# A change to a kernel

A Trainium2 kernel in Tile for eight cores. Each change is traced through the code before it is run; then its result is given, and at the end why.

## The inputs

From the reference program:

~~~python
D_MODEL = 1024
BATCH = 1
SEQ = 1024
DEPTH = 1
DEC_BATCH = 1
DEC_SEQ = 1024
PAST_LEN = 128
HEAD_DIM = 64
A_GROUPS = ((128, 1), (512, 4), (2048, 16))
A_HEADS_PER_GROUP = 4
A_HEADS = A_HEADS_PER_GROUP * len(A_GROUPS)
A_WIDTH = A_HEADS * HEAD_DIM
A_OUT = A_HEADS_PER_GROUP * HEAD_DIM
A_QBLOCK = 64
B_HEADS = 8
B_WIDTH = B_HEADS * HEAD_DIM
GRID_W = 64
NA_ROWS = 8
NA_COLS = 16
NA_QROWS = 8
NA_QCOLS = 16
ROPE_THETA = 500000.0
ROPE_DIMS = HEAD_DIM // 4
D_FF = 4 * D_MODEL
IN_COLS = 3 * A_WIDTH + 3 * B_WIDTH + 2 * D_MODEL
LN_EPS = 1e-5
DEEPNORM_ALPHA = (2.0 * DEPTH) ** 0.25
DEEPNORM_BETA = (8.0 * DEPTH) ** -0.25
NEG_INF = -1e30
kernel_name = "hybrid_dilated_neighbourhood_encoder"
_drawn_inputs = setup_float32
def setup_float32(seed: int = 0) -> dict:
    key = jax.random.key(0)
    ks = jax.random.split(key, 16)
    def nrm(k, shape, scale):
        return jax.random.normal(k, shape, jnp.float32) * scale
    return {
        'x_prompt': nrm(ks[0], (BATCH, SEQ, D_MODEL), 1.0),
        'x_sample': nrm(ks[1], (DEC_BATCH, DEC_SEQ, D_MODEL), 1.0),
        'w_in': nrm(ks[2], (DEPTH, D_MODEL, IN_COLS), D_MODEL ** -0.5),
        'b_gate': nrm(ks[3], (DEPTH, 2, D_MODEL), 0.1),
        'w_branch_a': nrm(ks[4], (DEPTH, A_OUT, D_MODEL), A_OUT ** -0.5),
        'w_branch_b': nrm(ks[5], (DEPTH, B_WIDTH, D_MODEL), B_WIDTH ** -0.5),
        'w_out': nrm(ks[6], (DEPTH, D_MODEL, D_MODEL), DEEPNORM_BETA * D_MODEL ** -0.5),
        'rel_pos_bias': nrm(ks[7], (DEPTH, B_HEADS, 2 * NA_ROWS - 1, 2 * NA_COLS - 1), 0.1),
        'ln1_g': 1.0 + nrm(ks[8], (DEPTH, D_MODEL), 0.02),
        'ln1_b': nrm(ks[9], (DEPTH, D_MODEL), 0.02),
        'w_ff1': nrm(ks[10], (DEPTH, D_MODEL, D_FF), D_MODEL ** -0.5),
        'b_ff1': nrm(ks[11], (DEPTH, D_FF), 0.02),
        'w_ff2': nrm(ks[12], (DEPTH, D_FF, D_MODEL), DEEPNORM_BETA * D_FF ** -0.5),
        'b_ff2': nrm(ks[13], (DEPTH, D_MODEL), 0.02),
        'ln2_g': 1.0 + nrm(ks[14], (DEPTH, D_MODEL), 0.02),
        'ln2_b': nrm(ks[15], (DEPTH, D_MODEL), 0.02),
    }
def setup_float32(seed=0):
    import zlib
    import numpy as np
    out = dict(_drawn_inputs(seed))
    spreads = {}
    factors = {'b_gate': 25.655,
     'rel_pos_bias': 8.0,
     'ln1_g': 7.681,
     'ln1_b': 7.326,
     'b_ff1': 19.572,
     'b_ff2': 120.487,
     'ln2_g': 24.19,
     'ln2_b': 23.892}
    for name, (base, spread) in spreads.items():
        noise = np.random.default_rng([zlib.crc32(name.encode()), seed]).standard_normal(out[name].shape)
        drawn = base * np.exp(spread * noise) if base else spread * noise
        out[name] = jnp.asarray(drawn.astype(out[name].dtype))
    for name, factor in factors.items():
        out[name] = (out[name] * factor).astype(out[name].dtype)
    return out
def setup_inputs():
    return {k: jnp.asarray(v).astype(jnp.bfloat16) for k, v in setup_float32(0).items()}
~~~

## The kernel

This version passes the check below.

~~~python
import numpy as np
import concourse.bass as bass
from concourse import mybir
from concourse.kernels.custom_comms.operand import get_peer_info
from concourse.libnrt import PhysicalAddress, logical_to_physical_core_id
BF = mybir.dt.bfloat16
F32 = mybir.dt.float32
ACT = mybir.ActivationFunctionType
ALU = mybir.AluOpType
NEG = -1e30
ALPHA = 2.0 ** 0.25
EPS = 1e-5
RG = [list(range(8))]
PW = 48
FA = 102
def input_shard_spec():
    return {}
def _np_bf16(a):
    import ml_dtypes
    return np.ascontiguousarray(np.asarray(a, dtype=np.float32).astype(ml_dtypes.bfloat16))
CCOLS = [(0, 23), (8, 31), (24, 31), (40, 24)]
CLO = [8, 0, 0, 0]
def _consts():
    half = 8
    inv = 500000.0 ** (-np.arange(half, dtype=np.float64) / half)
    ang = np.arange(1024, dtype=np.float64)[None, :] * inv[:, None]
    C = np.concatenate([np.cos(ang), np.cos(ang)], 0)
    S = np.concatenate([-np.sin(ang), np.sin(ang)], 0)
    rope = np.concatenate([C, S], 1)
    ident = np.eye(128)
    R = np.zeros((128, 128))
    for b in (0, 64):
        for i in range(8):
            R[b + i + 8, b + i] = 1
            R[b + i, b + i + 8] = 1
    p = np.arange(128)[:, None]
    kk = np.arange(256)[None, :]
    m0 = np.where(np.abs(kk - 64 - p) <= 64, 0, NEG)
    m1a = np.where(np.abs(kk - p) <= 64, 0, NEG)
    m1b = np.where(np.abs(kk - 128 - p) <= 64, 0, NEG)
    k1 = np.arange(128)[None, :]
    m2 = np.where((k1 % 2) == (p % 2), 0, NEG)
    small = np.concatenate([ident, R, m0, m1a, m1b, m2, ident[::-1]], 1)
    mb = []
    for Rr in range(2):
        for Cc in range(4):
            r = 8 * Rr + p // 16
            c = 16 * Cc + p % 16
            c0, n = CCOLS[Cc]
            kr = (4 * Rr + np.arange(12))[None, :, None]
            kc = (c0 + np.arange(n))[None, None, :]
            wr = np.clip(r - 4, 0, 8)[:, :, None]
            wc = np.clip(c - 8, 0, 48)[:, :, None]
            ok = (kr >= wr) & (kr < wr + 8) & (kc >= wc) & (kc < wc + 16)
            mb.append(np.where(ok, 0, NEG).reshape(128, -1))
    maskb = np.concatenate(mb, 1)
    return _np_bf16(rope), _np_bf16(small), _np_bf16(maskb)
def kernel(tc, ins, outs):
    nc = tc.nc
    rope_c, small_c, maskb_c = _consts()
    rope_d = nc.inline_tensor(rope_c, name="rope_c")
    small_d = nc.inline_tensor(small_c, name="small_c")
    maskb_d = nc.inline_tensor(maskb_c, name="maskb_c")
    TB = maskb_c.shape[1]
    win = ins["w_in"][0].rearrange("(k p) f -> p k f", p=128)
    stgA = nc.dram_tensor("stgA", [1024, FA], F32)
    stgB = nc.dram_tensor("stgB", [1024, 128], BF)
    vbd = nc.dram_tensor("vbd", [1024, 192], BF)
    rpbd = nc.dram_tensor("rpbd", [2, 24 * PW], BF)
    from contextlib import ExitStack
    es = ExitStack()
    with es:
        P = es.enter_context(tc.tile_pool(name="persist", bufs=1))
        PS = es.enter_context(tc.tile_pool(name="ps", bufs=1, space=bass.MemoryType.PSUM))
        def ps_mm(shape, dt=F32):
            return PS.tile(shape, dt, tag="mm", name="mm", bufs=3)
        def ps_s(shape, dt=F32):
            return PS.tile(shape, dt, tag="s", name="s", bufs=2)
        def ps_t(shape, dt=BF):
            return PS.tile(shape, dt, tag="t", name="t", bufs=3)
        def ps_v(shape, dt=F32):
            return PS.tile(shape, dt, tag="t", name="t", bufs=3)
        small = P.tile([128, 1280], BF, name="small")
        xown = P.tile([128, 2, 1024], BF, name="xown")
        vecs = P.tile([128, 64], F32, name="vecs")
        hb = P.tile([128, 16], F32, name="hb")
        halfc = P.tile([128, 1], F32, name="halfc")
        nc.gpsimd.memset(halfc[:], -0.5)
        x1T = P.tile([128, 8, 256], BF, name="x1T")
        ident = small[:, 0:128]
        Rm = small[:, 128:256]
        m0 = small[:, 256:512]
        m1 = [small[:, 512:768], small[:, 768:1024]]
        m2 = small[:, 1024:1152]
        J = small[:, 1152:1280]
        M = es.enter_context(tc.tile_pool(name="mid", bufs=1))
        KB = 1024
        wout = M.tile([128, 8, 1024], BF, name="wout", offset=0)
        mergedT = M.tile([128, 8, 256], BF, name="mergedT", offset=16 * KB)
        wbr = M.tile([128, 6, 1024], BF, name="wbr", offset=20 * KB)
        attnT = M.tile([128, 6, 256], BF, name="attnT", offset=32 * KB)
        sg = M.tile([128, 8, 512], BF, name="sg", offset=35 * KB)
        E = ExitStack()
        EP = E.enter_context(tc.tile_pool(name="early", bufs=1))
        WX = E.enter_context(tc.tile_pool(name="wgx", bufs=1))
        E1 = ExitStack()
        EA = E1.enter_context(tc.tile_pool(name="early1", bufs=1, side="right"))
        xT = EA.tile([128, 8, 1024], BF, name="xT")
        wqkv = EA.tile([128, 8, 960], BF, name="wqkv")
        rope = EA.tile([128, 2048], BF, name="rope")
        maskb = EA.tile([128, TB], BF, name="maskb")
        Eb = EA.tile([128, 2, 16 * PW], BF, name="Eb")
        Er = EA.tile([128, 2, 16 * PW], BF, name="Er")
        rp = EA.tile([2, 24, PW], BF, name="rp")
        vBn = EA.tile([128, 8, 192], BF, name="vBn")
        xoT = EP.tile([128, 8, 256], BF, name="xoT")
        Tb = EP.tile([128, 2, TB], BF, name="Tb")
        vecr = EP.tile([64, 128], BF, name="vecr")
        q01 = EP.tile([128, 1024], BF, name="q01")
        kz = [EP.tile([128, 1024], BF, tag=f"u{g}", name=f"kz{g}", bufs=1) for g in range(2)]
        q2 = EP.tile([128, 1024], BF, name="q2")
        k2 = EP.tile([128, 1024], BF, name="k2")
        qB = EP.tile([128, 1024], BF, name="qB")
        kBz = [EP.tile([128, 1024], BF, name=f"kBz{h}") for h in range(2)]
        nc.gpsimd.memset(kz[0][64:128, :], 0.0)
        nc.gpsimd.memset(kz[1][0:64, :], 0.0)
        nc.gpsimd.memset(q2[64:128, :], 0.0)
        nc.gpsimd.memset(k2[64:128, :], 0.0)
        nc.gpsimd.memset(kBz[0][64:128, :], 0.0)
        nc.gpsimd.memset(kBz[1][0:64, :], 0.0)
        vg0 = EP.tile([128, 9, 64], BF, name="vg0")
        vg1 = EP.tile([128, 8, 64], BF, name="vg1")
        vg2 = EP.tile([128, 8, 64], BF, name="vg2")
        vB = [EP.tile([128, 128], BF, name=f"vB{i}") for i in range(16)]
        oA = [EP.tile([128, 8, 34], F32, name=f"oA{g}") for g in range(3)]
        oB = EP.tile([128, 8, 128], BF, name="oB")
        got = {}
        def et(shape, dt, tag, bufs=2):
            return EP.tile(shape, dt, tag=tag, name=tag, bufs=bufs)
        es.enter_context(tc.manual_schedule(engines={mybir.EngineType.SP, mybir.EngineType.PE, mybir.EngineType.DVE, mybir.EngineType.Activation}))
        nc.vector.memset(rope[:, 0:1024], 1.0)
        nc.vector.memset(rope[:, 1024:2048], 0.0)
        nc.scalar.dma_start(small[:, 0:256], small_d[:, 0:256])
        pid = nc.partition_id()
        for p0 in (0, 64):
            nc.scalar.dma_start(rope[p0:p0 + 16, :], rope_d[:, :])
        j = pid % 4
        nc.vector.memset(rp[:], 0.0)
        nc.gpsimd.dma_start(rp[:, 4:19, 8:39], ins["rel_pos_bias"][0, bass.ds(j * 2, 2), :, :])
        nc.gpsimd.dma_start(rpbd[:, :], rp[:].rearrange("h a b -> h (a b)"))
        def ldx(*bounds):
            with tc.If(pid < 4) as br:
                for lo, hi in zip(bounds, bounds[1:]):
                    nc.sync.dma_start_transpose(out=xT[:, :, lo:hi], in_=ins["x_prompt"][0, lo:hi, :])
            with br.Else():
                for lo, hi in zip(bounds, bounds[1:]):
                    nc.sync.dma_start_transpose(out=xT[:, :, lo:hi], in_=ins["x_sample"][0, lo:hi, :])
        def ldq(a, off, n, step, w, eng=nc.sync):
            for i in range(n):
                eng.dma_start(wqkv[:, :, a + i * w:a + (i + 1) * w], win[:, :, bass.ds(j * w + off + i * step, w)])
        if True:
            ldq(0, 0, 2, 256, 64)
            ldx(0, 256)
            ldq(128, 768, 2, 256, 64)
            ldx(256, 512)
            ldq(256, 512, 2, 768, 64)
            ldx(512, 768, 1024)
            ldq(640, 1536, 3, 256, 64)
            nc.sync.dma_start(small[:, 256:1280], small_d[:, 256:1280])
            ldq(384, 2304, 2, 512, 128)
            ldq(832, 3328, 1, 512, 128)
            for s, nm in enumerate(("x_prompt", "x_sample")):
                nc.sync.dma_start_transpose(out=xoT[:, :, s * 128:(s + 1) * 128], in_=ins[nm][0, bass.ds(pid * 128, 128), :])
            nc.sync.dma_start(xown[:, 0, :], ins["x_prompt"][0, bass.ds(pid * 128, 128), :])
            nc.sync.dma_start(xown[:, 1, :], ins["x_sample"][0, bass.ds(pid * 128, 128), :])
            nc.sync.dma_start(vecr[0:16, :], ins["b_gate"][0].rearrange("g (k p) -> (g k) p", p=128))
            nc.sync.dma_start(vecr[16:24, :], ins["ln1_g"][0].rearrange("(k p) -> k p", p=128))
            nc.sync.dma_start(vecr[24:32, :], ins["ln1_b"][0].rearrange("(k p) -> k p", p=128))
            nc.sync.dma_start(vecr[32:64, :], ins["b_ff1"][0].rearrange("(k p) -> k p", p=128))
            nc.sync.dma_start(maskb[:], maskb_d[:, :])
            for h in range(2):
                src = bass.AP(rpbd, h * 24 * PW, [[PW, 8], [1, 16], [1, 16 * PW]])
                nc.sync.dma_start(Er[:, h, :], src)
            wg = [WX.tile([128, 2048], BF, name=f"wg{k}", offset=k * 4 * KB) for k in range(8)]
            def ldg(*ks):
                for k in ks:
                    nc.sync.dma_start(wg[k][:], win[:, k, 3840:5888])
            ldg(0, 1, 2)
        def proj1(hf, jobs, parts=1):
            w = 512 // parts
            pss = [ps_mm([128, 512]) for _ in jobs]
            for c in range(parts):
                for ps, (a, evac) in zip(pss, jobs):
                    for k in range(8):
                        nc.tensor.matmul(ps[:, c * w:(c + 1) * w], wqkv[:, k, a:a + 128], xT[:, k, hf * 512 + c * w:hf * 512 + (c + 1) * w],
                                         start=(k == 0), stop=(k == 7))
                        if k == 4:
                            flush()
                    if c == parts - 1:
                        evac(ps, hf)
        pend = []
        exchanged = []
        def flush():
            while pend:
                pend.pop(0)[1]()
        SWAP = list(range(8, 16)) + list(range(8)) + list(range(16, 32))
        def rope_evac(dsts):
            def f(ps, hf):
                sl = slice(hf * 512, (hf + 1) * 512)
                raw = EA.tile([128, 512], BF, tag="raw", name="raw", bufs=2)
                nc.scalar.copy(raw[:], ps[:])
                rot = EA.tile([128, 512], BF, tag="t2", name="t2", bufs=1)
                t1 = EA.tile([128, 512], BF, tag="t1", name="t1", bufs=1)
                def both():
                    nc.vector.tensor_mul(rot[:], rot[:], rope[:, 1024 + hf * 512:1024 + (hf + 1) * 512])
                def put(p0, n, dst, d0):
                    nc.vector.tensor_add(dst[d0:d0 + n, sl], t1[p0:p0 + n, :], rot[p0:p0 + n, :])
                work = [lambda: nc.vector.stream_shuffle(rot[:], raw[:], SWAP),
                        lambda: nc.vector.tensor_mul(t1[:], raw[:], rope[:, hf * 512:(hf + 1) * 512]), both]
                work += [lambda d=d: put(*d) for d in dsts]
                for i, w in enumerate(work):
                    pend.append([-4 * i, w])
            return f
        def kB_evac(ps, hf):
            hs = slice(hf * 512, (hf + 1) * 512)
            nc.scalar.copy(kBz[0][0:64, hs], ps[0:64, :])
            nc.scalar.copy(kBz[1][64:128, hs], ps[64:128, :])
        ev01 = [(0, rope_evac([(0, 128, q01, 0)])), (128, rope_evac([(0, 64, kz[0], 0), (64, 64, kz[1], 64)])),
                (256, rope_evac([(0, 64, q2, 0), (64, 64, k2, 0)]))]
        proj1(0, ev01[0:2], 2)
        proj1(0, ev01[2:3])
        proj1(1, ev01[0:1], 2)
        proj1(1, ev01[1:2])
        def vchunk(ps_ap, lhs, a, n):
            for k in range(8):
                nc.tensor.matmul(ps_ap, lhs(k), wqkv[:, k, a:a + n], start=(k == 0), stop=(k == 7))
        psv = ps_mm([128, 8, 64])
        for i in range(1, 8):
            o = 64 + 128 * (i - 1)
            vchunk(psv[:, i, :], lambda k: xT[:, k, o:o + 128], 640, 64)
            if i == 4:
                flush()
        nc.scalar.copy(vg0[:, 1:8, :], psv[:, 1:8, :])
        psv = ps_mm([64, 2, 64])
        for i, o in ((0, 0), (1, 960)):
            vchunk(psv[:, i, :], lambda k: xT[:, k, o:o + 64], 640, 64)
        nc.scalar.copy(vg0[0:64, 0:9:8, :], psv[:])
        def f_v(dst, view, a):
            psv = ps_mm([128, 8, 64])
            for i in range(8):
                for k in range(8):
                    nc.tensor.matmul(psv[:, i, :], view(i, k), wqkv[:, k, a:a + 64], start=(k == 0), stop=(k == 7))
                    if k % 4 == 3:
                        yield 140
            nc.vector.tensor_copy(dst[:], psv[:])
        def f_proj(a, evac, side=None, hfs=(0, 1)):
            for hf in hfs:
                ps = ps_mm([128, 512])
                for k in range(8):
                    nc.tensor.matmul(ps[:], wqkv[:, k, a:a + 128], xT[:, k, hf * 512:(hf + 1) * 512],
                                     start=(k == 0), stop=(k == 7))
                    yield 263
                    if side is not None and k % 4 == 3:
                        next(side, None)
                        yield 200
                evac(ps, hf)
        def q_evac(ps, hf):
            for Cc in range(4):
                nc.scalar.copy(qB[:, (hf * 4 + Cc) * 128:(hf * 4 + Cc + 1) * 128].rearrange("p (r c) -> p r c", c=16),
                               ps[:].rearrange("p (r c) -> p r c", c=64)[:, :, 16 * Cc:16 * Cc + 16])
        def f_vB():
            for t2 in range(4):
                psv = ps_mm([128, 2, 192])
                for t in range(2):
                    for k in range(8):
                        nc.tensor.matmul(psv[:, t, :], xT[:, k, (t2 * 2 + t) * 128:(t2 * 2 + t + 1) * 128],
                                         wqkv[:, k, 768:960], start=(k == 0), stop=(k == 7))
                        if k % 4 == 3:
                            yield 400
                nc.vector.tensor_copy(vBn[:, t2 * 2:t2 * 2 + 2, :], psv[:])
            nc.sync.dma_start(vbd[:, :].rearrange("(t p) f -> p t f", p=128), vBn[:])
            ldg(3)
            nc.sync.dma_start(vg2[:], vbd[:, 0:64].rearrange("(m r) f -> m r f", r=8))
            ldg(4, 5)
            for half in range(4):
                for Cc in range(4):
                    c0, n = CCOLS[Cc]
                    eng = nc.sync if Cc % 2 else nc.gpsimd
                    eng.dma_start(vB[half * 4 + Cc][0:4 * n, :],
                                      vbd[:, :].rearrange("(r c) f -> r c f", c=64)[4 * half:4 * half + 4, c0:c0 + n, 64:192])
            ldg(6, 7)
            nc.sync.dma_start(wbr[:, 0:2, :], ins["w_branch_a"][0].rearrange("(k p) f -> p k f", p=128))
            nc.sync.dma_start(wbr[:, 2:6, :], ins["w_branch_b"][0].rearrange("(k p) f -> p k f", p=128))
        offs = {}
        off = 0
        for Rr in range(2):
            for Cc in range(4):
                offs[(Rr, Cc)] = off
                off += 12 * CCOLS[Cc][1]
        def f_bias():
            for h in range(2):
                for q in range(2):
                    ps = ps_mm([128, 8 * PW])
                    nc.tensor.matmul(ps[:], J, Er[:, h, q * 8 * PW:(q + 1) * 8 * PW], start=True, stop=True)
                    nc.scalar.mul(Eb[:, h, q * 8 * PW:(q + 1) * 8 * PW], ps[:], 8.0)
                    yield
            for Rr in range(2):
                for Cc in range(4):
                    c0, n = CCOLS[Cc]
                    off = offs[(Rr, Cc)]
                    for h in range(2):
                        ev = Eb[:, h, :].rearrange("p (a b) -> p a b", b=PW)
                        ev = ev[:, 4 - 4 * Rr:16 - 4 * Rr, CLO[Cc]:CLO[Cc] + n]
                        nc.gpsimd.tensor_add(Tb[:, h, off:off + 12 * n].rearrange("p (a b) -> p a b", b=n), ev,
                                             maskb[:, off:off + 12 * n].rearrange("p (a b) -> p a b", b=n))
        tg = [EP.tile([128, 8, 64], BF, name=f"tg{g}") for g in range(3)]
        def combine():
            rA = got["A"]
            st = rA[:].bitcast(BF).rearrange("p r (g f) -> p r g f", f=68)
            stf = rA[:].rearrange("p r (g f) -> p r g f", f=34)
            cf = EP.tile([128, 8, 3], F32, name="cf")
            mm_ = EP.tile([128, 8], F32, name="mmx")
            nc.vector.tensor_copy(cf[:], stf[:, :, :, 32])
            nc.vector.tensor_reduce(mm_[:], cf[:], mybir.AxisListType.X, ALU.min)
            nc.vector.tensor_sub(cf[:], mm_[:].unsqueeze(2).to_broadcast([128, 8, 3]), cf[:])
            nc.scalar.activation(cf[:], cf[:], ACT.Exp)
            dn = EP.tile([128, 8, 3], F32, name="dn")
            nc.vector.tensor_mul(dn[:], cf[:], stf[:, :, :, 33])
            ds_ = EP.tile([128, 8], F32, name="ds_")
            nc.vector.tensor_reduce(ds_[:], dn[:], mybir.AxisListType.X, ALU.add)
            nc.vector.reciprocal(ds_[:], ds_[:])
            nc.vector.tensor_mul(cf[:], cf[:], ds_[:].unsqueeze(2).to_broadcast([128, 8, 3]))
            for g in range(3):
                nc.vector.tensor_mul(tg[g][:], st[:, :, g, 0:64], cf[:, :, g].unsqueeze(2).to_broadcast([128, 8, 64]))
            nc.vector.tensor_add(tg[0][:], tg[0][:], tg[1][:])
            nc.vector.tensor_add(tg[0][:], tg[0][:], tg[2][:])
        def transposes_A():
            for s in range(2):
                pt = ps_s([128, 2, 128], BF)
                for k in range(2):
                    nc.tensor.transpose(pt[:, k, :], tg[0][:, 4 * s + 2 * k:4 * s + 2 * k + 2, :].rearrange("p a b -> p (a b)"), ident)
                nc.scalar.copy(attnT[:, 0:2, s * 128:(s + 1) * 128], pt[:])
        def transposes_B():
            rB = got["B"]
            for s in range(2):
                pt = ps_t([128, 4, 128], BF)
                for k in range(4):
                    got["trB"] = nc.tensor.transpose(pt[:, k, :], rB[:, 4 * s + k, :], ident).ins.name
                nc.vector.tensor_copy(attnT[:, 2:6, s * 128:(s + 1) * 128], pt[:])
        def f_xo():
            pvv = ps_t([128, 64], BF)
            nc.tensor.transpose(pvv[:], vecr[:], ident[0:64, 0:64])
            nc.vector.tensor_copy(vecs[:], pvv[:])
            nc.vector.tensor_scalar(hb[:], vecs[:, 0:16], 0.5, None, ALU.mult)
            yield 70
        def f_gates():
            for f in range(8):
                if f == 7:
                    transposes_A()
                ps = ps_mm([128, 512])
                th = et([128, 512], BF, "thm", 2)
                for g in range(2):
                    if f == 7 and g == 1:
                        assert exchanged
                        transposes_B()
                    for k in range(8):
                        nc.tensor.matmul(ps[:, g * 256:(g + 1) * 256], wg[k][:, g * 1024 + f * 128:g * 1024 + (f + 1) * 128],
                                         xoT[:, k, :], start=(k == 0), stop=(k == 7))
                        if k % 2 == 1:
                            yield 270
                def tanh(f=f, ps=ps, th=th):
                    for g in range(2):
                        nc.scalar.activation(th[:, g * 256:(g + 1) * 256], ps[:, g * 256:(g + 1) * 256], ACT.Tanh,
                                             bias=hb[:, g * 8 + f:g * 8 + f + 1], scale=0.5)
                pend.append([1, tanh])
                pend.append([-8, lambda f=f, th=th: nc.vector.tensor_scalar(sg[:, f, :], th[:], 0.5, 0.5, ALU.mult, ALU.add)])
                if f == 4:
                    combine()
        bias = f_bias()
        fillers = [
            ("vg1", f_v(vg1, lambda i, k: xT[:, k, :].rearrange("p (s r) -> p r s", r=4)[:, i // 2, 128 * (i % 2):128 * (i % 2) + 128], 704)),
            ("qk2", f_proj(256, ev01[2][1], None, (1,))),
            ("vB", f_vB()),
            ("xo", f_xo()),
            ("qB", f_proj(384, q_evac, bias)),
            ("kB", f_proj(512, kB_evac, bias)),
            ("gates", f_gates()),
        ]
        done = set()
        credit = [0.0]
        def step():
            name, gen = fillers[0]
            try:
                c = next(gen)
                for p in pend:
                    p[0] += 1
                for p in [p for p in pend if p[0] > 3]:
                    pend.remove(p)
                    p[1]()
                return c
            except StopIteration:
                done.add(name)
                fillers.pop(0)
                return 0
        def fill(ns):
            credit[0] += ns
            while fillers and credit[0] > 0:
                credit[0] -= step()
        def require(*names):
            if all(n in done for n in names):
                return
            while not all(n in done for n in names):
                step()
            flush()
        def block(q, k, mask, nk, chunks, fin, den, alt=False):
            c = {}
            def s1():
                ps = ps_s([128, nk])
                nc.tensor.matmul(ps[:], q(), k(), start=True, stop=True)
                st = ps
                negm = et([128, 1], F32, "negm", 4)[:, 0:1] if den is None else den[0]
                nc.vector.tensor_tensor_reduce(out=st[:, 0:nk], in0=ps[:], in1=mask, scale=-0.125, scalar=3e38,
                                               op0=ALU.add, op1=ALU.min, accum_out=negm)
                pb = et([128, 384], BF, "pb", 3)
                d = et([128, 1], F32, "den", 4)[:, 0:1] if den is None else den[1]
                nc.scalar.activation(pb[:, 0:nk], st[:, 0:nk], ACT.Exp, scale=-1.0, bias=negm, accum_out=d)
                c["pb"], c["d"] = pb, d
            def s2():
                pb = c["pb"]
                pt = ps_t([128, 3, 128], BF)
                ptb = et([128, 3, 128], BF, "ptb", 3)
                cpy = nc.scalar.copy if alt else nc.vector.tensor_copy
                o = 0
                for ci, (n, v) in enumerate(chunks):
                    nc.tensor.transpose(pt[0:n, ci, :], pb[:, o:o + n], ident)
                    o += n
                if all(ch[0] == chunks[0][0] for ch in chunks):
                    n = chunks[0][0]
                    cpy(ptb[0:n, 0:len(chunks), :], pt[0:n, 0:len(chunks), :])
                else:
                    for ci, (n, v) in enumerate(chunks):
                        cpy(ptb[0:n, ci, :], pt[0:n, ci, :])
                c["ptb"] = ptb
            def s3():
                pv = ps_v([128, 64])
                for ci, (n, v) in enumerate(chunks):
                    nc.tensor.matmul(pv[:], c["ptb"][0:n, ci, :], v, start=(ci == 0), stop=(ci == len(chunks) - 1))
                fin(pv, c["d"])
            return s1, s2, s3
        def finA(g, i):
            def f(pv, d):
                nc.scalar.copy(oA[g][:, i, 0:32].bitcast(BF), pv[:])
                if i == 7:
                    if g == 0:
                        nc.gpsimd.dma_start(stAv[0].rearrange("(b p) f -> p b f", p=128), oA[0][:])
                    elif g == 1:
                        for h in range(2):
                            nc.sync.dma_start(stAv[1][512 * h:512 * h + 512, :].rearrange("(p r) f -> p r f", r=4),
                                                oA[1][:].rearrange("p (r h) f -> p h r f", h=2)[:, h])
                    else:
                        nc.sync.dma_start(stAv[2].rearrange("(p i) f -> p i f", i=8), oA[2][:])
                        exchange_A()
            return f
        def exchange_A():
            rA = got["A"] = EP.tile([128, 8, FA], F32, tag="u0", name="rA", bufs=1)
            with tc.collective(replica_groups=RG, shared_outs=[rA[:]], sems=1) as cc:
                (recv,) = cc.sems
                inc = cc.remote_dma_broadcast_einops(rA[:], stgA[:, :], remote_sem=recv, rearrange="R (S p) f -> S p R f")
                cc.wait_inc(recv, inc, acquire=[rA[:]])
        def stA(g, i):
            return (oA[g][:, i, 32:33], oA[g][:, i, 33:34])
        def finB(i, h):
            def f(pv, d):
                rc = et([128, 1], F32, "rc", 4)
                nc.vector.reciprocal(rc[:], d)
                if h == 0:
                    nc.scalar.mul(oB[:, i, 0:64], pv[:], rc[:, 0:1])
                else:
                    nc.vector.tensor_scalar(oB[:, i, 64:128], pv[:], rc[:, 0:1], None, ALU.mult)
                if h == 1:
                    Rr, Cc = i // 4, i % 4
                    dst = stgB[:, :].rearrange("(r c) f -> r c f", c=64)[8 * Rr:8 * Rr + 8, 16 * Cc:16 * Cc + 16, :]
                    nc.sync.dma_start(dst, oB[:, i, :])
            return f
        stAv = [stgA[:, g * 34:(g + 1) * 34] for g in range(3)]
        q1v = q01[:].rearrange("p (s r) -> p r s", r=4)
        k1v = kz[1][:].rearrange("p (s r) -> p r s", r=4)
        q2v = q2[:].rearrange("p (m r) -> p r m", r=8)
        k2v = k2[:].rearrange("p (m r) -> p r m", r=8)
        qBv = qB[:].rearrange("p (b q) -> p b q", q=128)
        kBv = [kBz[h][:].rearrange("p (r c) -> p r c", c=64) for h in range(2)]
        jobs = []
        for i in range(8):
            lo, hi = max(0, 128 * i - 64), min(1024, 128 * i + 192)
            ch = [(64 if c in (0, 8) else 128, vg0[0:64 if c in (0, 8) else 128, c, :]) for c in (i, i + 1)]
            mo = lo - (128 * i - 64)
            jobs.append(((), block(lambda i=i: q01[:, 128 * i:128 * i + 128], lambda lo=lo, hi=hi: kz[0][:, lo:hi],
                                   m0[:, mo:mo + hi - lo], hi - lo, ch, finA(0, i), stA(0, i)), 800))
        for i in range(8):
            r, h = i // 2, i % 2
            jobs.append((("vg1",), block(lambda r=r, h=h: q1v[:, r, 128 * h:128 * h + 128], lambda r=r: k1v[:, r, :], m1[h], 256,
                                         [(128, vg1[:, 2 * r, :]), (128, vg1[:, 2 * r + 1, :])], finA(1, i), stA(1, i)), 800))
        for i in range(8):
            jobs.append((("vB", "qk2"), block(lambda i=i: q2v[:, i, :], lambda i=i: k2v[:, i, :], m2, 128,
                                               [(128, vg2[:, i, :])], finA(2, i), stA(2, i)), 800))
        for Rr in range(2):
            for Cc in range(4):
                c0, n = CCOLS[Cc]
                i = Rr * 4 + Cc
                for h in range(2):
                    o = offs[(Rr, Cc)]
                    ch = [(4 * n, vB[(Rr + a) * 4 + Cc][0:4 * n, 64 * h:64 * h + 64]) for a in range(3)]
                    jobs.append((("vB", "qB", "kB", "xo"),
                                 block(lambda h=h, i=i: qBv[:, i, :],
                                       lambda h=h, Rr=Rr, c0=c0, n=n: kBv[h][:, 4 * Rr:4 * Rr + 12, c0:c0 + n],
                                       Tb[:, h, o:o + 12 * n], 12 * n, ch, finB(i, h), None, alt=False), 430))
        def ldf(k, h, eng):
            return eng.dma_start(wff1[k][:, h * 2048:(h + 1) * 2048], ins["w_ff1"][0, k * 128:(k + 1) * 128, h * 2048:(h + 1) * 2048])
        e1_open = True
        N = len(jobs)
        for i in range(N + 3):
            w = jobs[min(i, N - 1)][2]
            if i < N:
                require(*jobs[i][0])
                if i >= 24 and e1_open:
                    e1_open = False
                    for _ in range(4):
                        step()
                    E1.close()
                    F1C = ExitStack()
                    F1 = F1C.enter_context(tc.tile_pool(name="ff1", bufs=1, side="right", reuse_waits="tile"))
                    wff1 = [F1.tile([128, 4096], BF, name=f"wff1_{k}") for k in range(8)]
                if i in (31, 34):
                    h = slice(0, 4) if i == 31 else slice(4, 8)
                    nc.scalar.dma_start(wout[:, h, :], ins["w_out"][0].rearrange("(k p) f -> p k f", p=128)[:, h, :])
                jobs[i][1][0]()
            fill(w / 2)
            if 0 <= i - 2 < N:
                jobs[i - 2][1][1]()
            fill(w / 2)
            if 0 <= i - 3 < N:
                jobs[i - 3][1][2]()
        rB = got["B"] = EP.tile([128, 8, 128], BF, tag="u1", name="rB", bufs=1)
        with tc.collective(replica_groups=RG, shared_outs=[rB[:]], sems=1) as cc:
            (recv,) = cc.sems
            inc = cc.remote_dma_broadcast_einops(rB[:], stgB[:, :], remote_sem=recv, rearrange="R (S p) f -> S p R f")
            cc.wait_inc(recv, inc, acquire=[rB[:]])
        exchanged.append(True)
        require("gates")
        flush()
        for h in range(2):
            for k in range(8):
                d = ldf(k, h, nc.sync)
                if h == 0 and k == 0:
                    tc.add_manual_dep(d.ins, got["trB"], mybir.DependencyInfo(mybir.DependencyClass.Sync, mybir.DependencyReason.DATA),
                                      reason="the exchange goes first")
        tms = [P.tile([128, 256], BF, name=f"tm{i}") for i in range(2)]
        tms += [M.tile([128, 256], BF, name=f"tm{2 + i}", offset=43 * KB + 512 * i) for i in range(2)]
        def branch(s, f):
            ps = (ps_mm if f % 2 else ps_s)([128, 256])
            fs = slice(f * 128, (f + 1) * 128)
            ts = slice(s * 128, (s + 1) * 128)
            for k in range(2):
                nc.tensor.matmul(ps[:, 0:128], wbr[:, k, fs], attnT[:, k, ts], start=(k == 0), stop=(k == 1))
            for k in range(2, 6):
                nc.tensor.matmul(ps[:, 128:256], wbr[:, k, fs], attnT[:, k, ts], start=(k == 2), stop=(k == 5))
            tm = tms[(8 * s + f) % 4]
            nc.vector.tensor_mul(tm[:].rearrange("p (g t) -> p g t", g=2), ps[:].rearrange("p (g t) -> p g t", g=2),
                                 sg[:, f, :].rearrange("p (g s t) -> p s g t", g=2, s=2)[:, s])
            nc.gpsimd.tensor_add(mergedT[:, f, ts], tm[:, 0:128], tm[:, 128:256])
        for f in range(8):
            branch(0, f)
        for f in range(4):
            branch(1, f)
        E.close()
        L = es.enter_context(tc.tile_pool(name="late", bufs=1, reuse_waits="tile"))
        wff2 = [L.tile([128, 4, 1024], BF, name=f"wff2_{k}") for k in range(8)]
        gb = L.tile([128, 5, 1024], BF, name="gb")
        z = [L.tile([128, 1024], F32, name=f"z{s}") for s in range(2)]
        xh = [L.tile([128, 1024], BF, name=f"xh{s}") for s in range(2)]
        def lt(shape, dt, tag, bufs=2):
            return L.tile(shape, dt, tag=tag, name=tag, bufs=bufs)
        for q in range(8):
            nc.sync.dma_start(wff2[q][:], ins["w_ff2"][0, q * 512:(q + 1) * 512, :].rearrange("(k p) f -> p k f", p=128))
        for i, nm in enumerate(["ln1_g", "ln1_b", "b_ff2", "ln2_g", "ln2_b"]):
            nc.sync.dma_start(gb[:, i, :], ins[nm][0:1, :].to_broadcast([128, 1024]))
        def ln_part(stt, zt, h):
            nc.vector.bn_stats(stt[:, h, :], zt[:, h * 512:(h + 1) * 512])
        def ln_stats(stt):
            mv = lt([128, 2], F32, "mv")
            nc.vector.bn_aggr(mv[:], stt[:].rearrange("p a b -> p (a b)"))
            rs = lt([128, 1], F32, "rs")
            nc.vector.tensor_scalar(rs[:], mv[:, 1:2], EPS, None, ALU.add)
            nc.gpsimd.tensor_tensor(rs[:], rs[:], halfc[:], ALU.pow)
            return mv, rs
        stts = [lt([128, 2, 6], F32, f"stt{s}", 1) for s in range(2)]
        lnv = {}
        def wo(s, h, mid=None):
            ps = ps_mm([128, 512])
            hs = slice(h * 512, (h + 1) * 512)
            for k in range(8):
                nc.tensor.matmul(ps[:], mergedT[:, k, s * 128:(s + 1) * 128], wout[:, k, hs], start=(k == 0), stop=(k == 7))
                if k == 4 and mid is not None:
                    mid()
            nc.vector.scalar_tensor_tensor(z[s][:, hs], xown[:, s, hs], ALPHA, ps[:], ALU.mult, ALU.add)
            ln_part(stts[s], z[s], h)
            if h == 1:
                lnv[s] = ln_stats(stts[s])
        def norm(s):
            mv, rs = lnv[s]
            nc.vector.tensor_scalar(xh[s][:], z[s][:], mv[:, 0:1], rs[:, 0:1], ALU.subtract, ALU.mult)
        def x1t(s):
            pts = [ps_t([128, 4, 128], BF) for _ in range(2)]
            for k in range(8):
                nc.tensor.transpose(pts[k % 2][:, k // 2, :], xh[s][:, k * 128:(k + 1) * 128], ident)
            for k in range(8):
                pk = pts[k % 2][:, k // 2, :]
                if k % 2:
                    nc.scalar.activation(x1T[:, k, s * 128:(s + 1) * 128], pk, ACT.Identity, bias=vecs[:, 24 + k:25 + k], scale=vecs[:, 16 + k:17 + k])
                else:
                    nc.vector.tensor_scalar(x1T[:, k, s * 128:(s + 1) * 128], pk, vecs[:, 16 + k:17 + k], vecs[:, 24 + k:25 + k], ALU.mult, ALU.add)
        def ff1(f, t0, n):
            ps = ps_mm([128, n])
            for k in range(8):
                nc.tensor.matmul(ps[:], wff1[k][:, f * 128:(f + 1) * 128], x1T[:, k, t0:t0 + n], start=(k == 0), stop=(k == 7))
            rl = lt([128, 256], BF, "rl", 3)
            nc.scalar.activation(rl[:, 0:n], ps[:], ACT.Relu, bias=vecs[:, 32 + f:33 + f])
            (nc.gpsimd if n == 128 and t0 == 0 else nc.vector).tensor_mul(hidT[:, f, t0:t0 + n], rl[:, 0:n], rl[:, 0:n])
        wo(0, 0)
        for f in range(4, 8):
            branch(1, f)
        wo(0, 1)
        norm(0)
        wo(1, 0)
        wo(1, 1, lambda: x1t(0))
        hidT = M.tile([128, 32, 256], BF, name="hidT", offset=20 * KB)
        xr = [M.tile([128, 1024], F32, name=f"xr{s}", offset=(36 + 4 * s) * KB) for s in range(2)]
        NF = 12
        norm(1)
        for f in range(NF):
            if f == NF - 2:
                x1t(1)
            ff1(f, 0, 128)
        for f in range(NF):
            ff1(f, 128, 128)
        for f in range(NF, 32):
            ff1(f, 0, 256)
        nc.vector.scalar_tensor_tensor(gb[:, 1, :], gb[:, 1, :], ALPHA, gb[:, 2, :], ALU.mult, ALU.add)
        for s in range(2):
            nc.gpsimd.tensor_mul(xr[s][:], xh[s][:], gb[:, 0, :])
            nc.vector.scalar_tensor_tensor(xr[s][:], xr[s][:], ALPHA, gb[:, 1, :], ALU.mult, ALU.add)
        F1C.close()
        GP = es.enter_context(tc.tile_pool(name="gat", bufs=1, side="right", reuse_waits="tile"))
        gat = [GP.tile([128, 8, 1024], BF, name=f"gat{s}") for s in range(2)]
        CH = [slice(q * 256, (q + 1) * 256) for q in range(4)]
        stq = [lt([128, 6, 6], F32, "stq0", 1)] * 2
        with tc.collective(replica_groups=RG, shared_outs=[gat[0][:], gat[1][:]], sems=8) as cc:
            for s in range(2):
                for c0, n in ((0, 512), (512, 384), (896, 128)):
                    ps = ps_mm([128, n])
                    for f in range(32):
                        nc.tensor.matmul(ps[:], hidT[:, f, s * 128:(s + 1) * 128], wff2[f // 4][:, f % 4, c0:c0 + n], start=(f == 0), stop=(f == 31))
                    nc.vector.tensor_add(z[s][:, c0:c0 + n], ps[:], xr[s][:, c0:c0 + n])
                    w = 256 if c0 == 0 else 128
                    for q in range(n // w):
                        nc.vector.bn_stats(stq[s][:, (q if c0 == 0 else c0 // 128 - 2 + q), :], z[s][:, c0 + q * w:c0 + (q + 1) * w])
                mv, rs = ln_stats(stq[s])
                def gain(hs):
                    nc.vector.scalar_tensor_tensor(z[s][:, hs], z[s][:, hs], mv[:, 0:1], gb[:, 3, hs], ALU.subtract, ALU.mult)
                gain(CH[0])
                gain(CH[1])
                for h, hs in enumerate(CH):
                    if h > 1:
                        gain(hs)
                    nc.vector.scalar_tensor_tensor(xh[s][:, hs], z[s][:, hs], rs[:, 0:1], gb[:, 4, hs], ALU.mult, ALU.add)
                    recv = cc.sems[4 * s + h]
                    for arm in tc.SwitchCoreId([mybir.EngineType.Pool], n=128):
                        rank = arm.logical % 8
                        base = arm.logical - rank
                        phys = [PhysicalAddress.from_phys(logical_to_physical_core_id(base + r, 0)) for r in range(8)]
                        peer = [get_peer_info(phys[r], phys[0]) for r in range(8)]
                        if rank == 0:
                            if s == 0 and h == 0:
                                cc.wait_entry_barrier(synchronizes=[])
                            cc.wait_inc(recv, sum(bin(peer[r].peer_dma_mask).count("1") for r in range(1, 8)), acquire=[gat[s][:, :, hs]])
                        else:
                            cc.remote_dma(gat[s][:, rank, hs], xh[s][:, hs], remote_sem=recv, pid=peer[rank].peer_pid,
                                          routing_id=peer[rank].peer_routing_id, dma_engine_mask=peer[rank].peer_dma_mask)
                for h in range(2):
                    nc.scalar.dma_start(outs[s][0, 0:128, h * 512:(h + 1) * 512], xh[s][:, h * 512:(h + 1) * 512], cond=pid < 1)
                for h, hs in enumerate(CH):
                    nc.sync.dma_start(outs[s][0, 128:1024, hs].rearrange("(r p) f -> p r f", p=128), gat[s][:, 1:8, hs], cond=pid < 1)
~~~

## The check

Each version is built for the chip and then run in the instruction-level simulator with its race detector on. The run must end, and the outputs must be finite and agree with the reference within bounds. A version can fail by a data race, a semaphore race, a deadlock, NaN or inf, wrong values, a read of memory that it has not written, or a refusal by the build. The simulator fills memory that was never written with NaN and refuses most reads of bytes that still belong to an earlier tile. Tile gives a tile its slot at its first write; tiles of one tag take their slots in the order in which the code first writes them, while other ready work may be reordered; a deadlock over slots is found when the kernel is built. The race detector takes semaphore waits and drains, with what follows from them, as order. Queue order serves between TensorE's matmuls and transposes, except in the row-tile case below; on another engine it does not order a compute instruction's write after an earlier compute instruction's read, whatever the distance. It also counts as data races, when nothing orders them, two engines on one PSUM bank and 32-partition quadrant, reads included; two matmuls from different row tiles of one tiling mode into one bank and quadrant; and two Pool instructions in which different Q7 cores both read or both write the same 16 partitions, the cores being counted from each operand's start partition. A wait on an engine's compute instruction covers its earlier compute instructions. Most reads of SBUF or PSUM bytes last written under another tensor's name are refused, padding included.

## Change 1, to the kernel above

~~~diff
--- before.py
+++ after.py
@@ -185,7 +185,7 @@
             def ldg(*ks):
                 for k in ks:
                     nc.sync.dma_start(wg[k][:], win[:, k, 3840:5888])
-            ldg(0, 1, 2)
+            ldg(0)
         def proj1(hf, jobs, parts=1):
             w = 512 // parts
             pss = [ps_mm([128, 512]) for _ in jobs]
@@ -279,16 +279,16 @@
                             yield 400
                 nc.vector.tensor_copy(vBn[:, t2 * 2:t2 * 2 + 2, :], psv[:])
             nc.sync.dma_start(vbd[:, :].rearrange("(t p) f -> p t f", p=128), vBn[:])
-            ldg(3)
+            ldg(1, 2)
             nc.sync.dma_start(vg2[:], vbd[:, 0:64].rearrange("(m r) f -> m r f", r=8))
-            ldg(4, 5)
+            ldg(3, 4)
             for half in range(4):
                 for Cc in range(4):
                     c0, n = CCOLS[Cc]
                     eng = nc.sync if Cc % 2 else nc.gpsimd
                     eng.dma_start(vB[half * 4 + Cc][0:4 * n, :],
                                       vbd[:, :].rearrange("(r c) f -> r c f", c=64)[4 * half:4 * half + 4, c0:c0 + n, 64:192])
-            ldg(6, 7)
+            ldg(5, 6, 7)
             nc.sync.dma_start(wbr[:, 0:2, :], ins["w_branch_a"][0].rearrange("(k p) f -> p k f", p=128))
             nc.sync.dma_start(wbr[:, 2:6, :], ins["w_branch_b"][0].rearrange("(k p) f -> p k f", p=128))
         offs = {}
@@ -378,15 +378,16 @@
                     combine()
         bias = f_bias()
         fillers = [
+            ("vB", f_vB()),
             ("vg1", f_v(vg1, lambda i, k: xT[:, k, :].rearrange("p (s r) -> p r s", r=4)[:, i // 2, 128 * (i % 2):128 * (i % 2) + 128], 704)),
             ("qk2", f_proj(256, ev01[2][1], None, (1,))),
-            ("vB", f_vB()),
             ("xo", f_xo()),
             ("qB", f_proj(384, q_evac, bias)),
             ("kB", f_proj(512, kB_evac, bias)),
             ("gates", f_gates()),
         ]
         done = set()
+        seen = set()
         credit = [0.0]
         def step():
             name, gen = fillers[0]
@@ -407,8 +408,9 @@
             while fillers and credit[0] > 0:
                 credit[0] -= step()
         def require(*names):
-            if all(n in done for n in names):
+            if all(n in seen for n in names):
                 return
+            seen.update(names)
             while not all(n in done for n in names):
                 step()
             flush()
~~~

### Trace

1. Hunks in order.
- `ldg(0)` replaces `ldg(0, 1, 2)` in the first SP sequence: tiles `wg0..wg2`.
- In `f_vB`, `ldg(1, 2)`, `ldg(3, 4)`, `ldg(5, 6, 7)` replace `ldg(3)`, `ldg(4, 5)`, `ldg(6, 7)`, around the `vbd` round trip.
- `("vB", f_vB())` becomes the first filler; it touches `vBn`, `vbd`, `vg2`, `vB`, `wbr` and PSUM tag `mm`.
- A set `seen` is added; `require` returns early on `seen`, not `done`.

2. Is each `wg[k]` still loaded exactly once? The calls cover 0; 1, 2; 3, 4; 5, 6, 7: eight tiles, each 4 KB at its own `offset=k * 4 * KB`. The reader is `wg[k][:, ...]` in `f_gates`, the last filler. `step` drains fillers strictly from the front, so the loads are traced before that reader. Closed.

3. Does `f_vB` running first read anything not yet traced? It reads all 1024 columns of `xT` and `wqkv[:, k, 768:960]`. `ldq(640, 1536, 3, 256, 64)` writes columns 640:832 and `ldq(832, 3328, 1, 512, 128)` writes 832:960, both traced before any filler. PE may wait longer for the second, but those SP loads need nothing from PE. Closed.

4. The loop by hand. Each of jobs 0..7 gives 2 × 400 ns of credit; `f_vB` yields 4 × 2 × 2 = 16 times at 400, so i=0..7 consume exactly those 16 yields. At i=8, `require("vg1")` takes the 17th `next`: last `tensor_copy` to `vBn`, write of `vbd`, then the loads. It then runs the whole of `vg1` and flushes. Job 8's `s3`, which reads `vg1`, comes later. Could SP block in a cycle? The `vbd` write waits for DVE copies already traced; `vg2` waits for that write. The later SP stores of `oA[1]`, `oA[2]` and `oB` stand behind loads that need none of them. No cycle.

5. i=8..15 give 6400 ns. `qk2` costs 8 × 263 = 2104, `xo` 70, leaving about 4226 for `qB`, whose total is 16 × 263 + 4 × 200 = 5008. So `qk2` is in `done` before i=16. Its evac queues five items with counts 0, -4, -8, -12, -16; the last, the add into `k2`, needs 20 increments. The `next` that ends `qk2` adds none; `xo` adds one and `qB` about seventeen.

6. Could job 16 then read `k2` before that add is traced? With a test on `done`, `require("vB", "qk2")` would return at once, leaving the add pending. The new test is on `seen`, which holds only `vg1`, so the call adds both names, finds its loop already satisfied and reaches `flush()`. The add precedes `jobs[16]`'s `s1`. This suspicion closes on `flush()`.

7. Can `seen` give a false return? Names enter just before a loop that ends only when all are done, and nothing re-enters `require` inside it. `("vB", "qB", "kB", "xo")` and `gates` each have a first call with an unseen name. Closed.

8. Scratch: `raw` has two slots, `t2` and `t1` one each. Earlier evacuations were flushed in `proj1` or at `i == 4` of the `vg0` loop, so the previous users are traced before `qk2` writes. The `qk2` items end by i=16, before `E1.close()` at i=24. No released tile is touched.

9. i=16..23 give another 6400 against about 782 left of `qB` and 5008 of `kB`: `gates` starts at about i=23 with two or three steps. The bias side generator gets four `next` calls from `qB`; the first from `kB` issues the `Tb` adds, so `Eb` and `maskb` are used before E1 closes. `thm` is first taken before `E1.close()`, as the four explicit `step()` calls also arrange.

10. Does the earlier `gates` meet `combine()` too soon? It runs after 40 yields; `got["A"]` is set at i=26, when roughly a dozen steps have run. Steps through i=42: about 3 + 4 + 19 × 430/270 ≈ 37. `assert exchanged` lies after 60 yields and is reached only in `require("gates")`. Closed.

11. PSUM: `psv` in `f_vB` is 2 × 192 × 4 = 1536 bytes, one bank. Its second group starts after the first is complete, so the `has_written` clearing described on the Trainium skill's PSUM page loses no partial sum. `mm` has three slots; `qB` with bias holds two. The earlier `pvv` of `xo` takes one `t` slot and its DVE copy follows immediately. No slot wait points forwards.

12. No fault was found. The riskiest new access is job 16's read of `k2` (and `q2`) after `qk2` finished inside `fill`; the `flush()` reached through the `seen` test closes it. The rest moves loads earlier or later with their readers still behind them. The forecast is a pass.

Verdict before the run: it passes the check (chance of passing: 88 in 100).

### Result

The version passed the check.

## Why change 1 passed

A near version read memory that it had not written, or went out of bounds:

~~~text
concourse.bass_interp.WorkerFailure: Worker process crashed during simulation: 1 (exit code 1), 2 (exit code 1), 3 (exit code 1), 4 (exit code 1), 5 (exit code 1), 6 (exit code 1), 7 (exit code 1), 8 (exit code 1)
Worker 1 raised RuntimeError: Attempt to read data for sbuf tensor k2_139 (id: 32) accessed memory that's partially uninitialized
(The other workers' errors are in this exception's `raised`, and on stderr.)
~~~

From that version to this one:

~~~diff
--- before.py
+++ after.py
@@ -388,4 +388,5 @@
         ]
         done = set()
+        seen = set()
         credit = [0.0]
         def step():
@@ -408,6 +409,7 @@
                 credit[0] -= step()
         def require(*names):
-            if all(n in done for n in names):
+            if all(n in seen for n in names):
                 return
+            seen.update(names)
             while not all(n in done for n in names):
                 step()
~~~

The weakest place is job 16's read of `k2`, after `qk2` has finished inside `fill`. `rope_evac` queues the add into `k2[0:64, 512:1024]` at count -16, and `step` runs it only when the count passes 3, that is after 20 increments. By i=16 `xo` has given one increment and `qB` seventeen, so the count is 2 and the add is untraced. `k2v[:, i, :]` strides over all 1024 columns and would take in columns of that unwritten half.

The line that keeps it right is `if all(n in seen for n in names):`. At i=16 `seen` holds only `vg1`, so `require("vB", "qk2")` goes on to `flush()`. In the near version the test was on `done`; both names were there, `require` returned, and `flush()` was skipped. The message names `k2_139` as "partially uninitialized"; the only reader of `k2` traced before that add is `jobs[16]`'s first matmul, since the first `fill` of i=16 gives the two missing increments. The add into the second half of `q2` needs 16 increments and had run.

In the kernel before the change `vB` stood behind `qk2`: its 16 yields, one from `xo` and 8 from `qB` make 25, so the add was traced in time. The deciding rule is in the code: a finished filler does not mean that its queued evacuation has been traced.

On a chip. No chip run of this version is shown, and a pass in the simulator leaves that open.

The trace in hindsight. The forecast was right. Steps 5 and 6 decided it: the queued `k2` add needs 20 increments, gets 18 by i=16, and is traced by the `flush()` that the `seen` test leaves reachable. The near version's message agrees with that count: it shows `k2` partly unwritten at the read, though it gives no number.

Step 9 has one false clause: "`thm` is first taken before `E1.close()`". A slot is given at first write. The first write is in `tanh`, queued by the ninth `next` of `gates`; only seven (three from `fill`, four explicit) run before `E1.close()`. Only the `et` call comes earlier. Nothing in the forecast rested on it.

The pass also settles, for the simulator, step 4's doubt about a wait cycle and step 10's about `combine()` and `assert exchanged`.

To carry over. When fillers are reordered in a kernel whose evacuations are queued and traced by later steps, count the increments between a producer's end and its first reader, and check that an early return in the gate cannot skip the flush.
